# A change to a kernel

A Trainium2 kernel in Tile. Each change is traced through the code before it is run; then its result is given, and at the end why.

## The inputs

From the reference program:

~~~python
D_MODEL = 1024
BATCH = 1
SEQ = 1024
DEPTH = 1
CHUNK = 64
MIX_WIDTH = D_MODEL
POOL_WIDTH = D_MODEL // 2
POOL_GROUPS = 4
POOL_GROUP_DIM = POOL_WIDTH // POOL_GROUPS
POOL_WINDOWS = (2, 4, 8, 16)
GDN_WIDTH = MIX_WIDTH - POOL_WIDTH
GDN_HEADS = 4
GDN_HEAD_DIM = GDN_WIDTH // GDN_HEADS
CONV_WIDTH = 4
D_FF = 4 * D_MODEL
EPS = 1e-6
IN_WIDTH = POOL_WIDTH + 4 * GDN_WIDTH + 2 * GDN_HEADS
kernel_name = "hybrid_pool_gdn_trunk"
_drawn_inputs = setup_inputs
def setup_inputs(seed: int = 0) -> dict:
    key = jax.random.key(seed)
    ks = jax.random.split(key, 16)
    nrm = jax.random.normal
    H, Dh = GDN_HEADS, GDN_HEAD_DIM
    x = nrm(ks[0], (BATCH, SEQ, D_MODEL), jnp.float32)
    norm_mix = 1.0 + 0.02 * nrm(ks[1], (DEPTH, D_MODEL), jnp.float32)
    w_in = nrm(ks[2], (DEPTH, D_MODEL, IN_WIDTH), jnp.float32) * D_MODEL ** -0.5
    conv_w = nrm(ks[3], (DEPTH, CONV_WIDTH, 3 * GDN_WIDTH), jnp.float32) * CONV_WIDTH ** -0.5
    w_pool = nrm(ks[4], (DEPTH, POOL_GROUPS, POOL_GROUP_DIM, POOL_GROUP_DIM), jnp.float32) * POOL_GROUP_DIM ** -0.5
    pool_scale = 1.0 + 0.1 * nrm(ks[5], (DEPTH, POOL_WIDTH), jnp.float32)
    a_log = jnp.log(jax.random.uniform(ks[6], (DEPTH, H), jnp.float32, 1.0, 16.0))
    dt = jnp.exp(jax.random.uniform(ks[7], (DEPTH, H), jnp.float32, math.log(1e-3), math.log(1e-1)))
    dt_bias = dt + jnp.log(-jnp.expm1(-dt))
    gdn_norm = 1.0 + 0.02 * nrm(ks[8], (DEPTH, Dh), jnp.float32)
    w_out = nrm(ks[9], (DEPTH, MIX_WIDTH, D_MODEL), jnp.float32) * MIX_WIDTH ** -0.5
    norm_mlp = 1.0 + 0.02 * nrm(ks[10], (DEPTH, D_MODEL), jnp.float32)
    w_up = nrm(ks[11], (DEPTH, D_MODEL, D_FF), jnp.float32) * D_MODEL ** -0.5
    w_down = nrm(ks[12], (DEPTH, D_FF, D_MODEL), jnp.float32) * D_FF ** -0.5
    norm_final = 1.0 + 0.02 * nrm(ks[13], (D_MODEL,), jnp.float32)
    return {"x": x, "norm_mix": norm_mix, "w_in": w_in, "conv_w": conv_w, "w_pool": w_pool,
            "pool_scale": pool_scale, "a_log": a_log, "dt_bias": dt_bias, "gdn_norm": gdn_norm,
            "w_out": w_out, "norm_mlp": norm_mlp, "w_up": w_up, "w_down": w_down,
            "norm_final": norm_final}
def setup_inputs(seed=0):
    import zlib
    import numpy as np
    out = dict(_drawn_inputs(seed))
    spreads = {}
    factors = {'norm_mix': 3.284,
     'gdn_norm': 20.044,
     'norm_mlp': 11.431,
     'norm_final': 20.313,
     'pool_scale': 2.874}
    for name, (base, spread) in spreads.items():
        noise = np.random.default_rng([zlib.crc32(name.encode()), seed]).standard_normal(out[name].shape)
        drawn = base * np.exp(spread * noise) if base else spread * noise
        out[name] = __import__('jax').numpy.asarray(drawn.astype(out[name].dtype))
    for name, factor in factors.items():
        out[name] = (out[name] * factor).astype(out[name].dtype)
    return out
~~~

## The kernel

This version passes the check below.

~~~python
from contextlib import ExitStack
import concourse.bass as bass
import concourse.tile as tile
from concourse import mybir
from concourse._compat import with_exitstack
F32 = mybir.dt.float32
F32R = mybir.dt.float32r
F16 = mybir.dt.float16
AF = mybir.ActivationFunctionType
ALU = mybir.AluOpType
PSUM = bass.MemoryType.PSUM
P = 128
D = 1024
S = 1024
FF = 4096
KT = D // P
NT = S // P
NH = 4
HALF = 512
CH = HALF // P
EPS = 1e-6
@with_exitstack
def hybrid_trunk(ctx, tc, x, norm_mix, w_in, conv_w, w_pool, pool_scale, a_log, dt_bias,
                 gdn_norm, w_out, norm_mlp, w_up, w_down, norm_final, out):
    nc = tc.nc
    V, A, G, T = nc.vector, nc.scalar, nc.gpsimd, nc.tensor
    class Clocked:
        now = 0.0
        def matmul(self, out, lhsT, rhs, start, stop):
            n = 1
            for d in rhs.shape[1:]:
                n *= d
            rate = {F16: n, F32R: n if n >= 256 else 4 * n}.get(rhs.dtype, 4 * max(n, P))
            self.now += rate / 2400
            T0.matmul(out, lhsT, rhs, start=start, stop=stop)
        def transpose(self, out, in_, identity):
            self.now += 2 * P / 2400
            T0.transpose(out, in_, identity)
    T0, T = T, Clocked()
    ctx.enter_context(tc.manual_schedule(engines={mybir.EngineType.PE}))
    x2, out2 = x[0], out[0]
    w_in2, w_out2, w_up2, w_down2 = w_in[0], w_out[0], w_up[0], w_down[0]
    def opened(**kw):
        c = tc.tile_pool(**kw)
        return c, c.__enter__()
    def close(c):
        c.__exit__(None, None, None)
    const = ctx.enter_context(tc.tile_pool(name="const", bufs=1))
    ws = ctx.enter_context(tc.tile_pool(name="ws", bufs=2))
    big = ctx.enter_context(tc.tile_pool(name="big", bufs=9))
    psa = ctx.enter_context(tc.tile_pool(name="psa", bufs=2, space=PSUM))
    def acc_bank():
        return psa.tile([P, HALF], F32, name="acc", tag="acc")
    def big_tile(nm, shape, dt=F32):
        return big.tile([P] + shape, dt, name=nm, tag="big")
    xin = {}
    def load_x(i):
        xin[i] = []
        for j in range(2):
            t = big_tile("xin", [2, D])
            for e in range(2):
                r0 = (CH * i + 2 * j + e) * P
                nc.sync.dma_start(out=t[:, e, :], in_=x2[r0:r0 + P, :])
            xin[i].append(t)
    ident = const.tile([P, P], F32, name="ident")
    G.memset(ident, 1.0)
    G.affine_select(ident, ident, pattern=[[-1, P]], compare_op=ALU.is_equal, fill=0.0, base=0, channel_multiplier=1)
    mhalf = const.tile([P, 4], F32, name="mhalf")
    G.memset(mhalf, -0.5)
    gpc, gp = opened(name="gp", bufs=1, side="right")
    psgc, psg = opened(name="psg", bufs=6, space=PSUM)
    upc, upp = opened(name="up", bufs=1)
    cvc, cvp = opened(name="cv", bufs=2, side="right")
    def turned(nm, *srcs):
        n = sum(src.shape[0] for src in srcs)
        rows = cvp.tile([n, P], F32, name=f"r{nm}", tag="cy")
        r0 = 0
        for src in srcs:
            nc.sync.dma_start(out=rows[r0:r0 + src.shape[0]], in_=src)
            r0 += src.shape[0]
        return rows, const.tile([P, n], F32, name=nm)
    def turn_rows(rows, cols):
        n = cols.shape[-1]
        pc = work_bank()
        T.transpose(pc[:, :n], rows, ident[:n, :n])
        A.copy(cols, pc[:, :n])
    def work_bank():
        return psg.tile([P, HALF], F32, name="bank", tag="bank")
    load_x(0)
    nmix_rows, nmix = turned("nmix", norm_mix[0].rearrange("(k p) -> k p", p=P))
    turn_rows(nmix_rows, nmix)
    last = {}
    def split_w(src, shape, eng, hp=None, ht="wh", lt="wl", bufs=5, rp=None, rbufs=3):
        raw = (rp or ws).tile(shape, F32, name="raw", tag="raw", bufs=rbufs)
        last["load"] = nc.sync.dma_start(out=raw, in_=src)
        hp = hp or ws
        hi = hp.tile(shape, F32R, name=ht, tag=ht, bufs=bufs)
        lo = hp.tile(shape, F32R, name=lt, tag=lt, bufs=bufs)
        A.copy(hi, raw)
        eng.tensor_tensor(lo, raw, hi.bitcast(F32), op=ALU.subtract)
        return hi, lo
    def mm3(acc, wh, wl, mh, ml, first, last):
        T.matmul(acc, wh, mh, start=first, stop=False)
        T.matmul(acc, wh, ml, start=False, stop=False)
        T.matmul(acc, wl, mh, start=False, stop=last)
    def mm3_steps(acc, wh, wl, mh, ml, first, last):
        T.matmul(acc, wh, mh, start=first, stop=False)
        yield
        T.matmul(acc, wh, ml, start=False, stop=False)
        yield
        T.matmul(acc, wl, mh, start=False, stop=last)
        yield
    def rsqrt(s):
        n = s.shape[-1]
        last["rsqrt"] = G.tensor_tensor(s, s, mhalf[:, :n], op=ALU.pow)
    def rms_rstd(src, junk, st):
        A.activation(junk, src, AF.Square, accum_out=st)
        V.tensor_scalar(st, st, 1.0 / D, EPS, op0=ALU.mult, op1=ALU.add)
        rsqrt(st)
    def rms_tokens(src, xn):
        st = ws.tile([P, 1], F32, name="st", tag="st", bufs=4)
        rms_rstd(src, xn, st)
        V.tensor_scalar(xn, src, st, None, op0=ALU.mult)
    def turn(xs, k, pt, js=range(4)):
        for j in js:
            T.transpose(pt[:, j * P:(j + 1) * P], xs[j][:, k * P:(k + 1) * P], ident)
    def weigh(pt, k, hi, lo, nw):
        A.activation(hi, pt, AF.Copy, scale=nw[:, k:k + 1])
        last["lo"] = V.scalar_tensor_tensor(lo, pt, nw[:, k:k + 1], hi, op0=ALU.mult, op1=ALU.subtract)
    def u_part(i, q):
        return [upp.tile([P, 4, HALF], F32R, name=f"u{m}{i}", tag=f"u{m}", bufs=2) for m in "hl"]
    def norm_u(i):
        xs = []
        for j in range(2):
            xn = big_tile("xn", [2, D])
            for e in range(2):
                rms_tokens(xin[i][j][:, e, :], xn[:, e, :])
                xs.append(xn[:, e, :])
        return xs
    xs = norm_u(0)
    u = [([], []), ([], [])]
    banks = [acc_bank() if k < 2 else work_bank() for k in range(KT)]
    for j in range(4):
        for k in range(KT):
            turn(xs, k, banks[k], [j])
    for q in range(2):
        th, tl = u_part(0, q)
        for k in range(4):
            weigh(banks[4 * q + k], 4 * q + k, th[:, k, :], tl[:, k, :], nmix)
            u[0][0].append(th[:, k, :])
            u[0][1].append(tl[:, k, :])
    wv = w_in2.rearrange("(k p) c -> p k c", p=P)
    def in_weights(col, eng):
        return [split_w(wv[:, 2 * b:2 * b + 2, col:col + 256], [P, 2, 256], eng) for b in range(4)]
    first_weights = in_weights(512 + 512, G)
    ready = ExitStack()
    for what in ("load", "rsqrt", "lo"):
        ready.enter_context(tc.issue_after(last[what].ins))
    rows, cols = turned("cols", conv_w[0].rearrange("i (t p) -> (i t) p", p=P),
                        pool_scale[0].rearrange("(k p) -> k p", p=P), gdn_norm,
                        norm_mlp[0].rearrange("(k p) -> k p", p=P))
    pscale, gnorm, nmlp = cols[:, 48:52], const.tile([P, 1], F32, name="gnorm"), cols[:, 53:61]
    alog_b = const.tile([P, NH], F32, name="alog_b")
    dtb_b = const.tile([P, NH], F32, name="dtb_b")
    nc.sync.dma_start(out=alog_b, in_=a_log.broadcast_to([P, NH]))
    nc.sync.dma_start(out=dtb_b, in_=dt_bias.broadcast_to([P, NH]))
    wab_r = const.tile([P, KT, 8], F32, name="wab_r")
    nc.sync.dma_start(out=wab_r, in_=w_in2[:, 2560:2568].rearrange("(k p) c -> p k c", p=P))
    wab = const.tile([P, KT, 16], F32R, name="wab")
    V.tensor_copy(wab[:, :, 0:8], wab_r)
    V.tensor_tensor(wab[:, :, 8:16], wab_r, wab[:, :, 0:8], op=ALU.subtract)
    A.activation(alog_b, alog_b, AF.Exp)
    V.tensor_scalar(alog_b, alog_b, -1.0, None, op0=ALU.mult)
    low_t = cvp.tile([P, P], F32, name="low_t", tag="cy")
    G.memset(low_t, 1.0)
    G.affine_select(low_t, low_t, pattern=[[-1, P]], compare_op=ALU.is_gt, fill=0.0, base=0, channel_multiplier=1)
    u_r = const.tile([P, P], F32R, name="u_r")
    V.tensor_copy(u_r, low_t)
    ones_f = cvp.tile([P, P], F32, name="ones_f", tag="cy")
    G.memset(ones_f, 1.0)
    ones_r = const.tile([P, P], F32R, name="ones_r")
    V.tensor_copy(ones_r, ones_f)
    ones_c = const.tile([P, 1], F32, name="ones_c")
    G.memset(ones_c, 1.0)
    ident_h = const.tile([P, P], F16, name="ident_h")
    V.tensor_copy(ident_h, ident)
    upto = const.tile([P, P], F32, name="upto")
    V.tensor_tensor(upto, ones_f, low_t, op=ALU.subtract)
    upto_r = const.tile([P, P], F32R, name="upto_r")
    V.tensor_copy(upto_r, upto)
    lev = []
    for l in range(7):
        b = 1 << l
        m = const.tile([P, P], F16, name=f"lev{l}")
        nb = P // (2 * b)
        m3 = m.rearrange("p (n q) -> p n q", q=2 * b)
        G.memset(m3[:, :, 0:b], 0.0)
        G.memset(m3[:, :, b:2 * b], -1.0)
        G.affine_select(m3, m3, pattern=[[-2 * b, nb], [0, 2 * b]], compare_op=ALU.is_ge, fill=0.0, base=0,
                        channel_multiplier=1)
        G.affine_select(m3, m3, pattern=[[2 * b, nb], [0, 2 * b]], compare_op=ALU.is_gt, fill=0.0, base=b,
                        channel_multiplier=-1)
        lev.append(m)
    cnt_i = const.tile([P, 16], mybir.dt.int32, name="cnt_i")
    G.iota(cnt_i, pattern=[[1, 16]], base=1, channel_multiplier=0)
    rcnt = const.tile([P, 16], F32, name="rcnt")
    V.tensor_copy(rcnt, cnt_i)
    V.reciprocal(rcnt, rcnt)
    chalo = const.tile([P, 12, 3], F32, name="chalo")
    phalo = const.tile([P, NH, 16], F32, name="phalo")
    ready.close()
    flags, strands = {}, []
    def done(name, after=0.0):
        flags[name] = T.now + after
    def start(g):
        strands.append([g, T.now])
    def advance():
        for st in strands:
            if isinstance(st[1], str):
                if st[1] not in flags:
                    continue
                st[1] = flags[st[1]]
            if st[1] <= T.now:
                try:
                    r = next(st[0])
                    st[1] = r if isinstance(r, str) else T.now + r
                except StopIteration:
                    strands.remove(st)
                return True
        return False
    def run(dense):
        for r in dense:
            until = T.now + (r if isinstance(r, float) else 0.0)
            while T.now < until or isinstance(r, str) and not flags.get(r, T.now + 1) <= T.now:
                if not advance():
                    T.now += 0.1
            while advance():
                pass
    def finish():
        while strands:
            if not advance():
                T.now += 0.1
    sm = [P, CH, NH]
    def gates(i, hi, lo, res):
        def small(nm, dt=F32, keep=False):
            return const.tile(sm, dt, name=f"{nm}{i}" if keep else nm, tag=f"{nm}{i}" if keep else nm)
        pa = work_bank()
        for k in range(KT):
            T.matmul(pa[:16], wab[:, k, :], hi[k], start=(k == 0), stop=False)
            T.matmul(pa[:16], wab[:, k, :], lo[k], start=False, stop=(k == KT - 1))
        abT = cvp.tile([16, HALF], F32, name="abT", tag="cy")
        A.copy(abT, pa[:16])
        yield 1.5
        pa = work_bank()
        for c in range(CH):
            T.transpose(pa[:, c * 16:(c + 1) * 16], abT[:, c * P:(c + 1) * P], ident[:16, :16])
        ab2 = const.tile([P, CH, 16], F32, name="ab2", tag="ab2")
        A.copy(ab2, pa[:, :CH * 16].rearrange("p (c e) -> p c e", e=16))
        ab = const.tile([P, CH, 8], F32, name="ab", tag="ab")
        V.tensor_tensor(ab, ab2[:, :, 0:8], ab2[:, :, 8:16], op=ALU.add)
        ga, gr, ge, gu, gs = small("ga"), small("gr"), small("ge"), small("gu"), small("gs")
        g_hi, g_lo = small("g_hi", F32R, True), small("g_lo", F32R, True)
        beta, kds, egl, eg, neg = (small(nm, keep=True) for nm in ("beta", "kds", "egl", "eg", "neg"))
        V.tensor_tensor(ga, ab[:, :, 0:4], dtb_b.unsqueeze(1).broadcast_to(sm), op=ALU.add)
        V.tensor_scalar(gs, ga, -1.0, None, op0=ALU.mult)
        V.tensor_tensor(gs, ga, gs, op=ALU.max)
        A.activation(ge, gs, AF.Exp, scale=-1.0)
        V.tensor_scalar(gu, ge, 1.0, None, op0=ALU.add)
        V.tensor_scalar(gs, gu, -1.0, None, op0=ALU.add)
        V.tensor_tensor(gs, ge, gs, op=ALU.subtract)
        V.reciprocal(gr, gu)
        V.tensor_tensor(gs, gs, gr, op=ALU.mult)
        A.activation(gu, gu, AF.Ln)
        V.tensor_tensor(gu, gu, gs, op=ALU.add)
        V.tensor_scalar(ga, ga, 0.0, None, op0=ALU.max)
        V.tensor_tensor(ga, ga, gu, op=ALU.add)
        V.tensor_tensor(ga, ga, alog_b.unsqueeze(1).broadcast_to(sm), op=ALU.mult)
        V.tensor_copy(g_hi, ga)
        V.tensor_tensor(g_lo, ga, g_hi, op=ALU.subtract)
        A.activation(ge, ab[:, :, 4:8], AF.Exp, scale=-1.0)
        V.tensor_scalar(ge, ge, 1.0, None, op0=ALU.add)
        V.reciprocal(beta, ge)
        yield 6.0
        pg = work_bank()
        n = CH * NH
        for o, w in ((0, u_r), (n, ones_r), (2 * n, upto_r)):
            for first, g in ((True, g_hi), (False, g_lo)):
                T.matmul(pg[:, o:o + n], w, g.rearrange("p c h -> p (c h)"), start=first, stop=not first)
        A.activation(kds, pg[:, 0:n].rearrange("p (c h) -> p c h", h=NH), AF.Exp)
        V.tensor_tensor(kds, kds, beta, op=ALU.mult)
        A.activation(egl, pg[:, n:2 * n].rearrange("p (c h) -> p c h", h=NH), AF.Exp)
        A.activation(eg, pg[:, 2 * n:3 * n].rearrange("p (c h) -> p c h", h=NH), AF.Exp)
        V.tensor_scalar(neg, eg, -1.0, None, op0=ALU.mult)
        res[i] = g_hi, g_lo, beta, kds, egl, eg, neg
        done(f"gates{i}", 1.5)
    def conv_silu(i, acc, t, dst):
        cr = cvp.tile([P, 3 + HALF], F32, name="cr", tag="cr")
        if i == 0:
            V.memset(cr[:, 0:3], 0.0)
        else:
            V.tensor_copy(cr[:, 0:3], chalo[:, t, :])
        A.copy(cr[:, 3:], acc)
        if i == 0:
            V.tensor_copy(chalo[:, t, :], cr[:, HALF:HALF + 3])
        cy = cvp.tile([P, HALF], F32, name="cy", tag="cy")
        tap = [cols[:, e * 12 + t:e * 12 + t + 1] for e in range(4)]
        A.activation(cy, acc, AF.Copy, scale=tap[3])
        for e in range(3):
            V.scalar_tensor_tensor(cy, cr[:, e:e + HALF], tap[e], cy, op0=ALU.mult, op1=ALU.add)
        A.activation(dst, cy, AF.Tanh, scale=0.5)
        V.scalar_tensor_tensor(dst, dst, 1.0, cy, op0=ALU.add, op1=ALU.mult)
    def pool_group(i, acc, g, dst):
        w = 2 << g
        W = 16 + HALF
        pr = cvp.tile([P, W], F32, name="pr", tag="cr")
        if i == 0:
            V.memset(pr[:, 0:16], 0.0)
        else:
            V.tensor_copy(pr[:, 0:16], phalo[:, g, :])
        A.copy(pr[:, 16:], acc)
        if i == 0:
            V.tensor_copy(phalo[:, g, :], pr[:, HALF:HALF + 16])
        cur, n = pr, 1
        while n < w:
            nxt = cvp.tile([P, W], F32, name="nxt", tag="cy")
            V.tensor_copy(nxt[:, 0:n], cur[:, 0:n])
            V.tensor_tensor(nxt[:, n:], cur[:, n:], cur[:, :W - n], op=ALU.add)
            cur, n = nxt, 2 * n
        o = 16
        if i == 0:
            hd = const.tile([P, 16], F32, name="hd", tag="gr")
            V.tensor_scalar(hd, rcnt, 1.0 / w, None, op0=ALU.max)
            V.tensor_tensor(hd, hd, cur[:, 16:32], op=ALU.mult)
            V.tensor_tensor(pr[:, 16:32], hd, pr[:, 16:32], op=ALU.subtract)
            o = 32
        V.scalar_tensor_tensor(pr[:, o:], cur[:, o:], 1.0 / w, pr[:, o:], op0=ALU.mult, op1=ALU.subtract)
        wr = cvp.tile([P, P], F32, name="wr", tag="wr", bufs=1)
        nc.sync.dma_start(out=wr, in_=w_pool[0, g])
        wgh = cvp.tile([P, P], F32R, name="wgh", tag="wgh", bufs=1)
        wgl = cvp.tile([P, P], F32R, name="wgl", tag="wgl", bufs=1)
        V.tensor_copy(wgh, wr)
        V.tensor_tensor(wgl, wr, wgh, op=ALU.subtract)
        ph = cvp.tile([P, HALF], F32R, name="ph", tag="ph", bufs=1)
        pl = cvp.tile([P, HALF], F32R, name="pl", tag="pl", bufs=1)
        A.copy(ph, pr[:, 16:])
        V.tensor_tensor(pl, pr[:, 16:], ph, op=ALU.subtract)
        yield 8.0 + g
        pp = work_bank()
        mm3(pp, wgh, wgl, ph, pl, True, True)
        A.activation(dst, pp, AF.Copy, scale=pscale[:, g:g + 1])
        done(f"p{i}{g}", 1.5)
    qT, kT, vT, zT, pT = {}, {}, {}, {}, {}
    COL = {"q": (512, qT), "k": (1024, kT), "v": (1536, vT), "z": (2048, zT), "p": (0, pT)}
    def project(i, what, eng, between=None):
        c0, dst = COL[what]
        hi, lo = u[i]
        dst[i] = big_tile(f"{what}T", [NH, HALF])
        for j in range(2):
            if j and between:
                yield from between()
            col = c0 + 256 * j
            wt = first_weights if i == 0 and what == "k" and j == 0 else in_weights(col, eng)
            acc = [acc_bank(), acc_bank()]
            for q in range(2):
                if i == 1 and what == "k" and j == 0:
                    yield f"u1{q}"
                for t in range(2):
                    for k in range(4 * q, 4 * q + 4):
                        wh, wl = (m[:, k % 2, t * P:(t + 1) * P] for m in wt[k // 2])
                        yield from mm3_steps(acc[t], wh, wl, hi[k], lo[k], k == 0, k == KT - 1)
                    if q == 0:
                        continue
                    h = 2 * j + t
                    d = dst[i][:, h, :]
                    if what == "p":
                        start(pool_group(i, acc[t], h, d))
                    elif what == "z":
                        A.activation(d, acc[t], AF.Tanh, scale=0.5)
                        V.scalar_tensor_tensor(d, d, 1.0, acc[t], op0=ALU.add, op1=ALU.mult)
                    else:
                        conv_silu(i, acc[t], "qkv".index(what) * 4 + h, d)
                if i == 0 and what == "p" and j == 1:
                    done(f"u0{q}")
        done(f"{what}{i}", 6.0)
    SLACK = 2.0
    KHOP = 8.0
    gts = {}
    hs = [P, NH, P]
    def bc(m):
        return m.unsqueeze(1).broadcast_to(hs)
    def bcol(m):
        return m.unsqueeze(2).broadcast_to(hs)
    def flat(m):
        return m.rearrange("p h c -> p (h c)")
    def gt(nm, bufs=1, dt=F32, shape=hs, tag=None):
        return gp.tile(shape, dt, name=nm, tag=tag or nm, bufs=bufs)
    def bank():
        return work_bank().rearrange("p (h c) -> p h c", h=NH)
    def mm(acc, lhsT, rhs, start=True, stop=True):
        for h in range(NH):
            T.matmul(acc[:, h, :], lhsT[:, h, :], rhs[:, h, :], start=start, stop=stop)
    def tr(acc, src):
        for h in range(NH):
            T.transpose(acc[:, h, :], src[:, h, :], ident)
    def squares(src, acc):
        junk = gt("junk", dt=F16, shape=[P, P])
        for h in range(NH):
            A.activation(junk, src[:, h, :], AF.Square, accum_out=acc[:, h:h + 1])
    def of_half(m, c):
        return m[c // CH][:, :, (c % CH) * P:(c % CH + 1) * P]
    def prepare(c, r):
        g_hi, g_lo, beta, kds, egl, eg, neg = (m[:, c % CH, :] for m in gts[c // CH])
        rh, rl = gt("rh", dt=F32R), gt("rl", dt=F32R)
        for dst, gg in ((rh, g_hi), (rl, g_lo)):
            for h in range(NH):
                A.activation(dst[:, h, :], upto, AF.Copy, scale=gg[:, h:h + 1].bitcast(F32))
        yield 2.0 * SLACK
        pd, pk = bank(), bank()
        T.matmul(pd, u_r, flat(rh), start=True, stop=False)
        T.matmul(pd, u_r, flat(rl), start=False, stop=True)
        tr(pk, of_half(kT, c))
        dec = gt("dec")
        A.activation(dec, pd, AF.Exp)
        G.tensor_tensor(dec, dec, bc(upto), op=ALU.mult)
        ds = gt("ds", tag="rh")
        G.tensor_tensor(ds, dec, bc(ident), op=ALU.subtract)
        rk = gt("rk", 2, shape=[P, NH])
        squares(pk, rk)
        V.tensor_scalar(rk, rk, 4 * EPS, None, op0=ALU.add)
        rsqrt(rk)
        kn = gt("kn")
        V.tensor_tensor(kn, pk, bcol(rk), op=ALU.mult)
        yield KHOP
        if c > 1:
            yield f"scan{c - 2}"
        pn = bank()
        tr(pn, kn)
        knT = gt("knT", 2)
        A.copy(knT, pn)
        kd = gt("kd", 2)
        G.tensor_tensor(kd, kn, bcol(kds), op=ALU.mult)
        yield 1.2 * SLACK
        pm = bank()
        mm(pm, knT, knT)
        m = gt("m")
        for h in range(NH):
            V.scalar_tensor_tensor(m[:, h, :], pm[:, h, :], beta[:, h:h + 1], ds[:, h, :], op0=ALU.mult, op1=ALU.mult)
        m1, m2 = gt("m1", 2, F16), gt("m2", 2, F16)
        V.tensor_copy(m1, m)
        G.tensor_tensor(m2, m, m1, op=ALU.subtract)
        V.tensor_tensor(m1, m1, bc(ident_h), op=ALU.add)
        r.update(m1=m1, m2=m2, kd=kd, egl=egl, beta=beta, knT=knT, dec=dec, eg=eg, neg=neg)
        done(f"prepared{c}", 2.5 * SLACK)
    def query(c, r):
        qc = of_half(qT, c)
        sq = gt("sq")
        A.activation(sq, qc, AF.Square)
        yield 1.0 * SLACK
        pa, ps = bank(), work_bank()
        mm(pa, r["knT"], qc)
        for h in range(NH):
            T.matmul(ps[:, h:h + 1], sq[:, h, :], ones_c, start=True, stop=True)
        at = gt("at", 2)
        for h in range(NH):
            V.scalar_tensor_tensor(at[:, h, :], pa[:, h, :], r["beta"][:, h:h + 1], r["dec"][:, h, :], op0=ALU.mult,
                                   op1=ALU.mult)
        qe = gt("qe", 3, shape=[P, NH])
        V.tensor_scalar(qe, ps[:, 0:NH], 4 * EPS, EPS * P, op0=ALU.add, op1=ALU.mult)
        r.update(qe=qe, at=at)
        done(f"queried{c}")
    def invert(c, r):
        m1 = r["m1"]
        t, tt = gt("t", 3, F16), gt("tt", 3, F16)
        b0 = gt("bl", 2, F16)
        V.tensor_tensor(b0, m1, bc(lev[0]), op=ALU.mult)
        V.tensor_tensor(tt, b0, bc(ident_h), op=ALU.add)
        yield 1.0 * SLACK
        pt = bank()
        for h in range(NH):
            T.matmul(pt[:, h, :], tt[:, h, :], ident_h, start=True, stop=True)
        A.copy(t, pt)
        yield 0.9 * SLACK
        for l in range(1, 7):
            bl = gt("bl", 2, F16)
            G.tensor_tensor(bl, m1, bc(lev[l]), op=ALU.mult)
            px = bank()
            mm(px, bl, t)
            xx = gt("xx", dt=F16)
            V.tensor_tensor(xx, px, bc(ident), op=ALU.add)
            yield 1.0 * SLACK
            pt, ptt = bank(), bank()
            mm(pt, tt, xx)
            mm(ptt, xx, tt)
            t, tt = gt("t", 3, F16), gt("tt", 3, F16)
            A.copy(t, pt)
            A.copy(tt, ptt)
            if l < 6:
                yield 1.0 * SLACK
        r.update(t=t, tt=tt)
        done(f"inverted{c}", 1.0 * SLACK)
    def correct(c, r):
        m1, m2, t, tt = r["m1"], r["m2"], r["t"], r["tt"]
        pe = bank()
        for h in range(NH):
            T.matmul(pe[:, h, :], m1[:, h, :], t[:, h, :], start=True, stop=False)
            T.matmul(pe[:, h, :], m2[:, h, :], t[:, h, :], start=False, stop=True)
        ee = gt("ee", dt=F16)
        V.tensor_tensor(ee, bc(ident), pe, op=ALU.subtract)
        yield 1.0 * SLACK
        p1 = bank()
        mm(p1, ee, tt)
        hh = gt("hh", dt=F16)
        V.tensor_tensor(hh, p1, tt, op=ALU.add)
        yield 1.0 * SLACK
        yield f"scan{c - 1}" if c else "v0"
        if c == CH:
            yield "v1"
        p2, pv = bank(), bank()
        tr(pv, of_half(vT, c))
        mm(p2, ee, hh)
        ti = gt("ti")
        V.tensor_tensor(ti, p2, tt, op=ALU.add)
        v = gt("v")
        A.activation(v, pv, AF.Copy, scale=0.5)
        r.update(v=v, ti=ti)
        done(f"corrected{c}", 1.0 * SLACK)
    state = [None]
    def scan(c, r):
        old = state[0]
        w = r["v"]
        if old is not None:
            pw = bank()
            mm(pw, r["knT"], old)
            w = gt("w")
            for h in range(NH):
                V.scalar_tensor_tensor(w[:, h, :], pw[:, h, :], r["neg"][:, h:h + 1], r["v"][:, h, :], op0=ALU.mult,
                                       op1=ALU.add)
            yield 1.2 * SLACK
        py = bank()
        mm(py, r["ti"], w)
        y = gt("y")
        A.copy(y, py)
        yield 1.0 * SLACK
        if c < NT - 1:
            pst = bank()
            mm(pst, r["kd"], y)
            new = gt("s", 2)
            if old is None:
                V.tensor_copy(new, pst)
            else:
                for h in range(NH):
                    V.scalar_tensor_tensor(new[:, h, :], old[:, h, :], r["egl"][:, h:h + 1], pst[:, h, :], op0=ALU.mult,
                                           op1=ALU.add)
            state[0] = new
        po = bank()
        mm(po, r["at"], y)
        if old is not None:
            pq, on = bank(), gt("on", tag="w")
            mm(pq, of_half(qT, c), old)
            A.copy(on, po)
            for h in range(NH):
                V.scalar_tensor_tensor(on[:, h, :], pq[:, h, :], r["eg"][:, h:h + 1], on[:, h, :], op0=ALU.mult,
                                       op1=ALU.add)
            po = on
        so = gt("so", shape=[P, NH])
        squares(po, so)
        V.scalar_tensor_tensor(so, so, 1.0 / P, r["qe"], op0=ALU.mult, op1=ALU.add)
        rsqrt(so)
        on = po if old is not None else gt("on", tag="w")
        V.tensor_tensor(on, po, bcol(so), op=ALU.mult)
        done(f"scan{c}", 1.0)
        yield 4.0 * SLACK
        pt = bank()
        tr(pt, on)
        A.activation(of_half(qT, c), pt, AF.Copy, scale=gnorm)
        done(f"o{c}", 1.5)
    made = [{} for _ in range(NT)]
    def prepares():
        for c in range(NT):
            if c % CH == 0:
                yield f"k{c // CH}"
                yield f"gates{c // CH}"
            if c:
                yield f"queried{c - 1}"
            yield from prepare(c, made[c])
    def queries():
        for c in range(NT):
            yield f"prepared{c}"
            if c % CH == 0:
                yield f"q{c // CH}"
            yield from query(c, made[c])
    def inverts():
        for c in range(NT):
            yield f"prepared{c}"
            yield from invert(c, made[c])
    def corrects():
        for c in range(NT):
            yield f"inverted{c}"
            yield from correct(c, made[c])
    def scans():
        for c in range(NT):
            yield f"corrected{c}"
            yield f"queried{c}"
            yield from scan(c, made[c])
    def second_u(xs):
        for q in range(2):
            yield f"u0{q}"
            th, tl = u_part(1, q)
            for k in range(4):
                pt = work_bank()
                turn(xs, 4 * q + k, pt)
                weigh(pt, 4 * q + k, th[:, k, :], tl[:, k, :], nmix)
                u[1][0].append(th[:, k, :])
                u[1][1].append(tl[:, k, :])
                yield 0.5
            done(f"u1{q}", 1.0)
    wov = w_out2.rearrange("(k p) n -> p k n", p=P)
    ht, pools = [], {}
    def load_h(i):
        for j in range(2):
            t = big_tile("h", [2, D])
            for e in range(2):
                r0 = (CH * i + 2 * j + e) * P
                nc.sync.dma_start(out=t[:, e, :], in_=x2[r0:r0 + P, :])
            ht.extend([t[:, 0, :], t[:, 1, :]])
    def wout_weights(n, ks):
        return [split_w(wov[:, k, n * HALF:(n + 1) * HALF], [P, HALF], V,
                        *((pools["wo"], "woh", "wol", 4) if k >= 4 else ())) for k in ks]
    def gate_out(t):
        i, cs = t // CH, (t % CH) * P
        o = qT[i][:, :, cs:cs + P]
        G.tensor_tensor(o, o, zT[i][:, :, cs:cs + P], op=ALU.mult)
    def out_split(t):
        i, cs = t // CH, (t % CH) * P
        mh = pools["mo"].tile([P, KT, P], F32R, name="mh", tag="mh")
        ml = pools["mo"].tile([P, KT, P], F32R, name="ml", tag="ml")
        for o, src in ((0, pT), (4, qT)):
            A.copy(mh[:, o:o + 4, :], src[i][:, :, cs:cs + P])
            V.tensor_tensor(ml[:, o:o + 4, :], src[i][:, :, cs:cs + P], mh[:, o:o + 4, :], op=ALU.subtract)
        return mh, ml
    def out_proj(t, n, wt, bank, parts=None):
        mh, ml = parts or out_split(t)
        acc = bank()
        for k in range(KT):
            wh, wl = wt[k]
            yield from mm3_steps(acc, mh[:, k, :], ml[:, k, :], wh, wl, k == 0, k == KT - 1)
        hsl = ht[t][:, n * HALF:(n + 1) * HALF]
        V.tensor_tensor(hsl, acc, hsl, op=ALU.add)
    def gated(ts):
        for t in ts:
            yield f"o{t}"
            gate_out(t)
            yield 1.0
            done(f"g{t}", 0.5)
    wt = {}
    def late_cols():
        yield 4.0
        turn_rows(rows, cols)
        V.tensor_scalar(gnorm, cols[:, 52:53], 0.5, None, op0=ALU.mult)
    def conv_done():
        for g in range(NH):
            yield f"p1{g}"
        close(cvc)
        pools["moc"], pools["mo"] = opened(name="mo", bufs=2, side="right")
        start(gated(range(CH)))
    def dense():
        start(late_cols())
        yield from project(0, "k", G)
        start(gates(0, *u[0], gts))
        for strand in (scans, corrects, inverts, prepares, queries):
            start(strand())
        yield from project(0, "q", V)
        yield from project(0, "v", V)
        load_x(1)
        yield from project(0, "z", V)
        start(second_u(norm_u(1)))
        yield from project(0, "p", V)
        yield from project(1, "k", G)
        start(gates(1, *u[1], gts))
        yield from project(1, "q", G)
        yield from project(1, "v", G)
        yield from project(1, "p", G)
        yield from project(1, "z", G, conv_done)
        yield "g0"
        parts = out_split(0)
        wt[0] = wout_weights(0, range(4))
        close(upc)
        pools["woc"], pools["wo"] = opened(name="wo", bufs=2)
        wt[0] += wout_weights(0, range(4, KT))
        load_h(0)
        for n in range(2):
            if n:
                wt[1] = wout_weights(1, range(KT))
            for t in range(CH):
                if not n:
                    yield f"g{t}"
                yield from out_proj(t, n, wt[n], acc_bank, parts)
                parts = None
        load_h(1)
        start(gated(range(CH, NT - 1)))
        for t in range(CH, NT - 1):
            yield f"g{t}"
            yield from out_proj(t, 1, wt[1], acc_bank)
    def norm_v(i, j):
        xn = big_tile("xn2", [2, D])
        for e in range(2):
            rms_tokens(ht[CH * i + 2 * j + e], xn[:, e, :])
        return [xn[:, 0, :], xn[:, 1, :]]
    run(dense())
    xs = norm_v(0, 0) + norm_v(0, 1)
    finish()
    gate_out(NT - 1)
    close(pools["moc"])
    close(gpc)
    pools["moc"], pools["mo"] = opened(name="mo2", bufs=2)
    parts = out_split(NT - 1)
    u2c, u2p = opened(name="u2", bufs=1, side="right")
    w2c, w2p = opened(name="w2", bufs=4, side="right")
    vh, vl = ([u2p.tile([P, KT, HALF], F32R, name=f"v{m}0")] for m in "hl")
    def turn_v(i, xs):
        for k in range(KT):
            pt = acc_bank() if k < 2 else work_bank()
            turn(xs, k, pt)
            weigh(pt, k, vh[i][:, k, :], vl[i][:, k, :], nmlp)
    def whole(g):
        for _ in g:
            pass
    turn_v(0, xs)
    whole(out_proj(NT - 1, 1, wt[1], acc_bank, parts))
    wt[0] = [split_w(wov[:, k, :HALF], [P, HALF], V, *((w2p, "w2h", "w2l") if k >= 4 else (None, "wh", "wl")), 4 + (k < 4),
                     w2p, KT) for k in range(KT)]
    whole(out_proj(4, 0, wt[0], work_bank))
    whole(out_proj(5, 0, wt[0], work_bank))
    ys = norm_v(1, 0)
    whole(out_proj(6, 0, wt[0], work_bank))
    whole(out_proj(7, 0, wt[0], work_bank))
    ys += norm_v(1, 1)
    close(pools["moc"])
    close(pools["woc"])
    close(w2c)
    u3c, u3p = opened(name="u3", bufs=1, side="right")
    for m, v in (("h", vh), ("l", vl)):
        v.append(u3p.tile([P, KT, HALF], F32R, name=f"v{m}1"))
    mpc, mp = opened(name="mp", bufs=2)
    nfin = mp.tile([P, D], F32, name="nfin", tag="nfin", bufs=1)
    nc.sync.dma_start(out=nfin, in_=norm_final.rearrange("(o n) -> o n", o=1).broadcast_to([P, D]))
    wuv = w_up2.rearrange("(k p) f -> p k f", p=P)
    NG = FF // 256
    def up_tile(wt, f, halves=(0, 1), hf=None):
        hf = hf or big_tile("hf", [2, S], F32R)
        for i in halves:
            acc = work_bank()
            for k in range(KT):
                wh, wl = (m[:, k % 2, f * P:(f + 1) * P] for m in wt[k // 2])
                mm3(acc, wh, wl, vh[i][:, k, :], vl[i][:, k, :], k == 0, k == KT - 1)
            sl = slice(i * HALF, (i + 1) * HALF)
            r = mp.tile([P, HALF], F32, name="r", tag="r")
            A.activation(r, acc, AF.Relu)
            V.tensor_tensor(r, r, r, op=ALU.mult)
            A.copy(hf[:, 0, sl], r)
            V.tensor_tensor(hf[:, 1, sl], r, hf[:, 0, sl], op=ALU.subtract)
        return hf
    def down(wd, hf, last):
        for t in range(NT):
            ts = slice(t * P, (t + 1) * P)
            if last:
                st = ws.tile([P, 2], F32, name="st", tag="st", bufs=4)
                o = big_tile("o", [D])
            for n in range(2):
                ns = slice(n * HALF, (n + 1) * HALF)
                acc = work_bank()
                for f in range(2):
                    mm3(acc, hf[f][:, 0, ts], hf[f][:, 1, ts], *wd[f][n], f == 0, f == 1)
                hsl = ht[t][:, ns]
                V.tensor_tensor(hsl, acc, hsl, op=ALU.add)
                if last:
                    A.activation(acc, hsl, AF.Square, scale=1.0 / 32, accum_out=st[:, n:n + 1])
                    (V if n else G).tensor_tensor(o[:, ns], hsl, nfin[:, ns], op=ALU.mult)
            if last:
                V.scalar_tensor_tensor(st[:, 0:1], st[:, 0:1], EPS, st[:, 1:2], op0=ALU.add, op1=ALU.add)
                rsqrt(st[:, 0:1])
                V.tensor_scalar(o[:, :HALF], o[:, :HALF], st[:, 0:1], None, op0=ALU.mult)
                nc.sync.dma_start(out=out2[ts, :HALF], in_=o[:, :HALF])
                A.activation(o[:, HALF:], o[:, HALF:], AF.Copy, scale=st[:, 0:1])
                nc.sync.dma_start(out=out2[ts, HALF:], in_=o[:, HALF:])
    def up_weights(g):
        return [split_w(wuv[:, 2 * b:2 * b + 2, g * 256:(g + 1) * 256], [P, 2, 256], V,
                        *((mp, "wuh", "wul", 6) if g else ())) for b in range(4)]
    pend, wu = None, up_weights(0)
    for g in range(NG):
        if pend is None:
            hf = [up_tile(wu, f, (0,)) for f in range(2)]
            turn_v(1, ys)
            for f in range(2):
                up_tile(wu, f, (1,), hf[f])
        else:
            hf = [up_tile(wu, 0)]
            down(*pend, False)
            hf.append(up_tile(wu, 1))
        if g < NG - 1:
            wu = up_weights(g + 1)
        wd = [[split_w(w_down2[(2 * g + f) * P:(2 * g + f + 1) * P, n * HALF:(n + 1) * HALF], [P, HALF], V)
               for n in range(2)] for f in range(2)]
        pend = (wd, hf)
    down(*pend, True)
    close(mpc)
    close(u3c)
    close(u2c)
    close(psgc)
_INS = ['x', 'norm_mix', 'w_in', 'conv_w', 'w_pool', 'pool_scale', 'a_log', 'dt_bias', 'gdn_norm',
        'w_out', 'norm_mlp', 'w_up', 'w_down', 'norm_final']
_OUTS = [((1, 1024, 1024), 'float32')]
def kernel(**inputs):
    import numpy as _np
    import concourse.bacc as _bacc
    import concourse.tile as _tile
    from concourse import mybir as _mybir
    from concourse.bass_utils import run_bass_kernel_spmd as _run
    nc = _bacc.Bacc("TRN2", target_bir_lowering=False, num_devices=1)
    arrays, args = {}, []
    for name in _INS:
        a = _np.ascontiguousarray(inputs[name])
        arrays[f"in_{name}_dram"] = a
        args.append(nc.dram_tensor(f"in_{name}_dram", a.shape, _mybir.dt.from_np(a.dtype), kind="ExternalInput").ap())
    for i, (shape, dtype) in enumerate(_OUTS):
        dt = _mybir.dt.from_np(_np.dtype(dtype))
        args.append(nc.dram_tensor(f"out_{i}_dram", shape, dt, kind="ExternalOutput").ap())
    with _tile.TileContext(nc, schedule_with_timeline_sim=True) as tc:
        hybrid_trunk(tc, *args)
    r = _run(nc, [arrays], core_ids=[0])
    got = tuple(r.results[0][f"out_{i}_dram"] for i in range(len(_OUTS)))
    return got[0]
~~~

## The check

Each version is built for the chip and then run in the instruction-level simulator with its race detector on. The run must end, and the outputs must be finite and agree with the reference within bounds. A version can fail by a data race, a semaphore race, a deadlock, NaN or inf, wrong values, a read of memory that it has not written, or a refusal by the build. The simulator fills memory that was never written with NaN and refuses most reads of bytes that still belong to an earlier tile. Tile gives a tile its slot at its first write; tiles of one tag take their slots in the order in which the code first writes them, while other ready work may be reordered; a deadlock over slots is found when the kernel is built. The race detector takes semaphore waits and drains, with what follows from them, as order. Queue order serves between TensorE's matmuls and transposes, except in the row-tile case below; on another engine it does not order a compute instruction's write after an earlier compute instruction's read, whatever the distance. It also counts as data races, when nothing orders them, two engines on one PSUM bank and 32-partition quadrant, reads included; two matmuls from different row tiles of one tiling mode into one bank and quadrant; and two Pool instructions in which different Q7 cores both read or both write the same 16 partitions, the cores being counted from each operand's start partition. A wait on an engine's compute instruction covers its earlier compute instructions. Most reads of SBUF or PSUM bytes last written under another tensor's name are refused, padding included.

## Change 1, to the kernel above

~~~diff
--- before.py
+++ after.py
@@ -54,14 +54,13 @@
     def big_tile(nm, shape, dt=F32):
         return big.tile([P] + shape, dt, name=nm, tag="big")
     xin = {}
-    def load_x(i):
-        xin[i] = []
-        for j in range(2):
-            t = big_tile("xin", [2, D])
-            for e in range(2):
-                r0 = (CH * i + 2 * j + e) * P
-                nc.sync.dma_start(out=t[:, e, :], in_=x2[r0:r0 + P, :])
-            xin[i].append(t)
+    last = {}
+    def load_x(i, j):
+        t = big_tile("xin", [2, D])
+        for e in range(2):
+            r0 = (CH * i + 2 * j + e) * P
+            last["load"] = nc.sync.dma_start(out=t[:, e, :], in_=x2[r0:r0 + P, :])
+        xin[i, j] = t
     ident = const.tile([P, P], F32, name="ident")
     G.memset(ident, 1.0)
     G.affine_select(ident, ident, pattern=[[-1, P]], compare_op=ALU.is_equal, fill=0.0, base=0, channel_multiplier=1)
@@ -86,10 +85,9 @@
         A.copy(cols, pc[:, :n])
     def work_bank():
         return psg.tile([P, HALF], F32, name="bank", tag="bank")
-    load_x(0)
+    load_x(0, 0)
     nmix_rows, nmix = turned("nmix", norm_mix[0].rearrange("(k p) -> k p", p=P))
     turn_rows(nmix_rows, nmix)
-    last = {}
     def split_w(src, shape, eng, hp=None, ht="wh", lt="wl", bufs=5, rp=None, rbufs=3):
         raw = (rp or ws).tile(shape, F32, name="raw", tag="raw", bufs=rbufs)
         last["load"] = nc.sync.dma_start(out=raw, in_=src)
@@ -121,38 +119,51 @@
         st = ws.tile([P, 1], F32, name="st", tag="st", bufs=4)
         rms_rstd(src, xn, st)
         V.tensor_scalar(xn, src, st, None, op0=ALU.mult)
-    def turn(xs, k, pt, js=range(4)):
-        for j in js:
-            T.transpose(pt[:, j * P:(j + 1) * P], xs[j][:, k * P:(k + 1) * P], ident)
+    def turn(xs, k, pt):
+        for j, xn in enumerate(xs):
+            T.transpose(pt[:, j * P:(j + 1) * P], xn[:, k * P:(k + 1) * P], ident)
     def weigh(pt, k, hi, lo, nw):
         A.activation(hi, pt, AF.Copy, scale=nw[:, k:k + 1])
         last["lo"] = V.scalar_tensor_tensor(lo, pt, nw[:, k:k + 1], hi, op0=ALU.mult, op1=ALU.subtract)
     def u_part(i, q):
         return [upp.tile([P, 4, HALF], F32R, name=f"u{m}{i}", tag=f"u{m}", bufs=2) for m in "hl"]
-    def norm_u(i):
-        xs = []
-        for j in range(2):
-            xn = big_tile("xn", [2, D])
-            for e in range(2):
-                rms_tokens(xin[i][j][:, e, :], xn[:, e, :])
-                xs.append(xn[:, e, :])
-        return xs
-    xs = norm_u(0)
-    u = [([], []), ([], [])]
-    banks = [acc_bank() if k < 2 else work_bank() for k in range(KT)]
-    for j in range(4):
-        for k in range(KT):
-            turn(xs, k, banks[k], [j])
-    for q in range(2):
-        th, tl = u_part(0, q)
-        for k in range(4):
-            weigh(banks[4 * q + k], 4 * q + k, th[:, k, :], tl[:, k, :], nmix)
-            u[0][0].append(th[:, k, :])
-            u[0][1].append(tl[:, k, :])
+    def norm_u(i, j):
+        xn = big_tile("xn", [2, D])
+        for e in range(2):
+            rms_tokens(xin[i, j][:, e, :], xn[:, e, :])
+        return [xn[:, 0, :], xn[:, 1, :]]
     wv = w_in2.rearrange("(k p) c -> p k c", p=P)
     def in_weights(col, eng):
         return [split_w(wv[:, 2 * b:2 * b + 2, col:col + 256], [P, 2, 256], eng) for b in range(4)]
+    u = [([], []), ([], [])]
+    parts = [u_part(0, q) for q in range(2)]
+    for th, tl in parts:
+        for k in range(4):
+            u[0][0].append(th[:, k, :])
+            u[0][1].append(tl[:, k, :])
+    def some_tokens(xs, j):
+        banks = [work_bank().rearrange("p (k c) -> p k c", k=2) for _ in range(4)]
+        for e in range(2):
+            for k in range(KT):
+                T.transpose(banks[k // 2][:, k % 2, e * P:(e + 1) * P], xs[e][:, k * P:(k + 1) * P], ident)
+        for k in range(KT):
+            weigh(banks[k // 2][:, k % 2, :], k, u[0][0][k][:, 256 * j:256 * j + 256],
+                  u[0][1][k][:, 256 * j:256 * j + 256], nmix)
+    def first_products(j, t, ks):
+        cs = slice(256 * j, 256 * j + 256)
+        for k in ks:
+            wh, wl = (m[:, k % 2, t * P:(t + 1) * P] for m in first_weights[k // 2])
+            mm3(first_acc[t][:, cs], wh, wl, u[0][0][k][:, cs], u[0][1][k][:, cs], k == 0, k == KT - 1)
+    first_acc = [acc_bank(), acc_bank()]
+    xs = norm_u(0, 0)
     first_weights = in_weights(512 + 512, G)
+    load_x(0, 1)
+    some_tokens(xs, 0)
+    xs = norm_u(0, 1)
+    for t, q in ((0, 0), (1, 0), (0, 1)):
+        first_products(0, t, range(4 * q, 4 * q + 4))
+    some_tokens(xs, 1)
+    first_products(0, 1, range(4, KT))
     ready = ExitStack()
     for what in ("load", "rsqrt", "lo"):
         ready.enter_context(tc.issue_after(last[what].ins))
@@ -359,13 +370,19 @@
             if j and between:
                 yield from between()
             col = c0 + 256 * j
-            wt = first_weights if i == 0 and what == "k" and j == 0 else in_weights(col, eng)
-            acc = [acc_bank(), acc_bank()]
+            first = i == 0 and what == "k" and j == 0
+            if not first:
+                wt = in_weights(col, eng)
+            acc = first_acc if first else [acc_bank(), acc_bank()]
             for q in range(2):
                 if i == 1 and what == "k" and j == 0:
                     yield f"u1{q}"
                 for t in range(2):
                     for k in range(4 * q, 4 * q + 4):
+                        if first:
+                            first_products(1, t, [k])
+                            yield
+                            continue
                         wh, wl = (m[:, k % 2, t * P:(t + 1) * P] for m in wt[k // 2])
                         yield from mm3_steps(acc[t], wh, wl, hi[k], lo[k], k == 0, k == KT - 1)
                     if q == 0:
@@ -654,7 +671,7 @@
             done(f"g{t}", 0.5)
     wt = {}
     def late_cols():
-        yield 4.0
+        yield 1.5
         turn_rows(rows, cols)
         V.tensor_scalar(gnorm, cols[:, 52:53], 0.5, None, op0=ALU.mult)
     def conv_done():
@@ -671,9 +688,10 @@
             start(strand())
         yield from project(0, "q", V)
         yield from project(0, "v", V)
-        load_x(1)
+        for j in range(2):
+            load_x(1, j)
         yield from project(0, "z", V)
-        start(second_u(norm_u(1)))
+        start(second_u(norm_u(1, 0) + norm_u(1, 1)))
         yield from project(0, "p", V)
         yield from project(1, "k", G)
         start(gates(1, *u[1], gts))
~~~

### Trace

1. The diff, hunk by hunk.
 - `load_x(i, j)` now loads one `[P, 2, D]` tile of tag `big`, keys it `xin[i, j]`, and records `last["load"]`. `last = {}` moves up.
 - `load_x(0)` becomes `load_x(0, 0)`, and the later `last = {}` goes.
 - `turn` loses `js`. `norm_u(i, j)` returns two APs. The u tiles of half 0 are made up front. `some_tokens` uses four `bank` tiles per call. `first_products` accumulates 256 columns into `first_acc` (tag `acc`, two banks). `first_weights` and `load_x(0, 1)` move.
 - `project` uses `first_acc` and `first_products(1, t, [k])` for i=0, "k", j=0.
 - `late_cols` waits 1.5 instead of 4.0.
 - `dense` calls `load_x(1, j)` twice and `norm_u(1, 0) + norm_u(1, 1)`.

2. Names. `last` exists before `load_x(0, 0)` writes it. `first_products` closes over `first_weights` and `first_acc`, both bound before its first call. `parts` is rebound after `run(dense())`, while `dense` has its own local. In `project`, `wt` is unbound when `first` holds, but `continue` comes before `wh, wl = (... wt[k // 2])`. The remaining callers of `turn` pass four APs: `second_u` gets 2+2, and `turn_v` gets `norm_v(0,0)+norm_v(0,1)` or `ys`. This closes.

3. Token and column indices. `xin[0, j]` holds rows `(2j+e)*128`. `some_tokens(xs, j)` transposes token block e, feature block k, into `banks[k // 2][:, k % 2, e*P:(e+1)*P]`.
 - For k=0, e=0 that is columns 0..127 of bank 0. For k=5, e=1 it is bank 2, half 1, columns 384..511. For k=7, e=1 it is bank 3, columns 384..511.
 - `weigh` reads `[P, 256]` and writes `u[..][k][:, 256j:256j+256]`, so j=1 lands on 256..511, the place of tokens 256..511.
 - All eight k and both j are written. Columns 0:256 are written in `some_tokens(xs, 0)` before `first_products(0, ...)` reads them, and 256:512 before `first_products(1, ...)`. No u byte is read unwritten.

4. Could the second `start=True` in a `first_acc` bank harm the first group? The Trainium skill's PSUM page says a first matmul clears the written bits, not the data, over the whole 2 KiB bank in the written quadrants, so an open neighbouring group would lose its sum.
 - Bank t=0: the loop `((0, 0), (1, 0), (0, 1))` gives columns 0:256 k=0..3, then k=4..7. Complete, 24 matmuls.
 - Bank t=1: k=0..3 in the loop, then k=4..7 by `first_products(0, 1, range(4, KT))`. Complete.
 - Only afterwards does `project` issue `first_products(1, 0, [0])` with `start=True` on 256:512. It clears bits of 0:256, whose group is finished; no later matmul touches those columns before evacuation.
 - In `project` the order is t0 k0..3, t1 k0..3, t0 k4..7, t1 k4..7. Each bank has one open group and one start.
 - The transposes between the halves of bank t=1's first group go into `bank` tiles, not `acc`. The sums survive.

5. Coverage of the products. For each t and each half, k=0..7 each get the three terms of `mm3` once, with weights `first_weights[k // 2]`, `k % 2`, columns `t*P`. After q=1, `conv_silu(0, acc[t], 4 + t, d)` reads all 512 columns. `acc` is `first_acc`. Values match the old ones.

6. Two engines on one PSUM bank. A bank now holds two k. ScalarE reads the k=1 half, which has no data dependence on VectorE's read of the k=0 half. Does nothing order them? Both reads are of the same tile, and Tile's bank tracking serialises any same-bank pair of two engines within a tensor. The trace order A(k0), V(k0), A(k1), V(k1) gives a chain without a cycle, since V(k0) needs only A(k0). All 16 transposes are traced before the first `weigh`, so PE never returns to a bank being read. Closed by that tracking.

7. PSUM slots. `bank` has six: one from `turn_rows` for nmix, four for j=0, four for j=1, making nine. The seventh to ninth need three releases. These come from `A.copy(nmix)` and the `weigh` pairs of j=0, which depend only on transposes already earlier in the PE order. `acc` has two, both taken by `first_acc` and held until the two `conv_silu` calls. The next `acc_bank()` writes come at j=1, after both, and nothing else asks for `acc` meanwhile. No cycle.

8. SBUF slots. `big` gets xin, xn, xin, xn, four of nine as before. `raw` has three slots and four loads: the fourth waits for the first A.copy and G subtract, which need no x tile. At worst the x(0,1) DMAs traced behind it start later. `wh`/`wl` take four of five. `uh`/`ul` have two slots each and two tiles each, first written q=0 then q=1 as k rises to 4. `st` uses four of four.

9. Write after read on u. `some_tokens(xs, 1)` writes columns 256:512 while PE may be reading 0:256. Those are disjoint, and even a coarse dependence points backwards in the trace. `first_products(0, 1, range(4, KT))` comes after in trace and nothing in `some_tokens` needs it.

10. `late_cols` timing: `cols` must be written in the trace before `conv_silu` takes its taps. A product of 256 columns costs 256/2400 = 0.107, so one k costs 0.32.
 - The first item of `dense` comes after one k (0.32). `run` then advances `late_cols` to its `yield 1.5`, due at 1.82.
 - After six k, T is at 1.92 and `turn_rows(rows, cols)` is traced.
 - `conv_silu` for t=0 comes after twelve k, at 3.84, so `cols` exists. The former 4.0 would have been due at 4.32, too late; the new value is what closes this.

11. The `cy` tag, two slots: rnmix, rcols, low_t, ones_f. `low_t` lives until `upto`, which needs `ones_f`, so `ones_f` must wait for rcols, released by the transpose in `late_cols`. Does anything before that transpose in PE order need ones_f? The six products before it need u and `first_weights` only. The edge for VectorE hangs on `last["lo"]`, the last `weigh` of `some_tokens(xs, 1)`, so the constants queue behind what those products need. The G edge hangs on the rsqrt of `norm_u(0, 1)`, and the G subtracts of `first_weights` are traced before and do not depend on the block. The SP edge now hangs on the x(0,1) load, which precedes the constant loads. No loop.

12. The later part. `load_x(1, 0)` and `load_x(1, 1)` write the same two tiles in the same order. `norm_u(1, ...)` does the same work as before. Strands after the first projection wait on flags (`k0`, `gates0`, `prepared..`), so the shorter first part moves T.now without moving a read before its write.

13. Operand legality: F32R lhsT `[128, 128]`, F32R rhs `[128, 256]`, fp32 output of 1 KiB within one bank. The rearranged bank slices step only within a partition. SBUF totals do not grow.

14. Weighing. No fault found. The riskiest access is the second `start=True` into a `first_acc` bank, closed by the completed first group (`first_products(0, 1, range(4, KT))` traced before `project`). Next is the shared bank read in `weigh`, closed by bank tracking, and `yield 1.5`, which falls before the twelfth k. The forecast is a pass.

Verdict before the run: it passes the check (chance of passing: 90 in 100).

### Result

The version passed the check.

## Why change 1 passed

A near version read memory that it had not written, or went out of bounds:

~~~text
RuntimeError: Attempt to read data for sbuf tensor cols_275 (id: 35) accessed memory that's uninitialized
~~~

From that version to this one:

~~~diff
--- before.py
+++ after.py
@@ -672,5 +672,5 @@
     wt = {}
     def late_cols():
-        yield 4.0
+        yield 1.5
         turn_rows(rows, cols)
         V.tensor_scalar(gnorm, cols[:, 52:53], 0.5, None, op0=ALU.mult)
~~~

`late_cols` is the only writer of `cols`, and `conv_silu` reads `cols` for its taps, so the writer must be placed first. The strand clock `T.now` decides this.

The change shortens the work inside `dense` before the first `conv_silu`: `first_products(1, t, [k])` covers 256 columns, so one k costs 3 × 256/2400 = 0.32. `late_cols` is first advanced after one k. With `yield 4.0` it is due 4.32 after the start of `dense`, but the first `conv_silu` comes after twelve k, at 3.84. The taps are then read before `turn_rows(rows, cols)` is written, which matches the near version's message about `cols_275`. With `yield 1.5` the strand is due at 1.82 and runs after the sixth k, at 1.92. The two versions differ in that line alone.

The kernel before the change kept 4.0 safely: its first `conv_silu` followed 36 matmuls of 512 columns (7.68) and the transpose of `turn_rows` (0.107), at 7.79, against a due time of about 4.21.

The rule comes from the code (the writer must be issued before the reader) and the message. The other risk, a second `start=True` in a `first_acc` bank, is closed because the group on columns 0:256 is complete. The PSUM page says that only bits are cleared, not data.

On a chip. No chip run of this version is shown, and a pass in the simulator leaves that open.

The trace in hindsight. Step 10 decided it and foresaw the near version's failure. Its "at 3.84" is the time with `yield 4.0`. In this version `turn_rows` adds 2 × 128/2400 = 0.107 first, so the first `conv_silu` comes at 3.95, still after `cols`.

Step 11's "The six products before it" is short: on TensorE, sixteen k of the first half and six k of the second precede that transpose. Its conclusion stands, since all of them need only u and `first_weights`.

Step 12 says that the strands after the first projection wait on flags. `gates(0, *u[0], gts)` does not: it starts at once and then waits only by time (1.5 and 6.0). It reads nothing that a timed strand other than itself writes, so for it the step's conclusion stands.

The pass settles, for the simulator, the doubts over the second start flag (step 4), the two-engine reads of a bank (step 6), the slots (steps 7 and 8) and the `cy` tag (step 11).

To carry over. When a change shortens the dense work on a modelled clock, recompute when each timed strand that writes a constant falls due, and compare that with the first read of the constant in issue order.
